# A change to a kernel

A Trainium2 kernel in Tile. Each change is traced through the code before it is run; then its result is given, and at the end why.

## The inputs

From the reference program:

~~~python
D_MODEL = 1024
BATCH = 1
SEQ = 512
DEPTH = 1
DEC_BATCH = 8
DEC_SEQ = 1
PAST_LEN = 4096
PAGE_SIZE = 128
W_A = D_MODEL
N_BLOCKS_A = 8
BLK_A = W_A // N_BLOCKS_A
CONV_A = 4
LRU_C = 8.0
W_B = D_MODEL // 2
CONV_B = 31
W_C = D_MODEL // 2
GS_C = 16
G_C = W_C // GS_C
P_C = 64
N_BRANCH = 3
IN_W = W_A + 2 * W_B + W_C + N_BRANCH * D_MODEL
D_FF = int(math.ceil(8 * D_MODEL / 3 / 256) * 256)
EPS = 1e-6
kernel_name = 'hybrid_rglru_conformer_s5_step'
~~~

The reference program's inputs, by name, type and shape:

~~~text
x_prompt: float32 [1, 512, 1024]
x_sample: float32 [8, 1, 1024]
state_lru_conv: float32 [1, 8, 3, 1024]
state_lru_h: float32 [1, 8, 1024]
state_cfm_conv: float32 [1, 8, 30, 512]
state_ssm_re: float32 [1, 8, 32, 64]
state_ssm_im: float32 [1, 8, 32, 64]
g_mix: float32 [1, 1024]
w_in: float32 [1, 1024, 5632]
w_conv_a: float32 [1, 4, 1024]
b_conv_a: float32 [1, 1024]
w_rg: float32 [1, 8, 128, 128]
b_rg: float32 [1, 1024]
w_ig: float32 [1, 8, 128, 128]
b_ig: float32 [1, 1024]
lam_a: float32 [1, 1024]
w_dw_b: float32 [1, 31, 512]
b_dw_b: float32 [1, 512]
ln_g_b: float32 [1, 512]
ln_b_b: float32 [1, 512]
lam_re: float32 [1, 32, 64]
lam_im: float32 [1, 32, 64]
log_dt: float32 [1, 32]
b_ssm_re: float32 [1, 32, 64, 16]
b_ssm_im: float32 [1, 32, 64, 16]
c_ssm_re: float32 [1, 32, 16, 64]
c_ssm_im: float32 [1, 32, 16, 64]
d_ssm: float32 [1, 512]
w_glu_c: float32 [1, 512, 512]
b_glu_c: float32 [1, 512]
b_gate: float32 [1, 3072]
w_pa: float32 [1, 1024, 1024]
w_pb: float32 [1, 512, 1024]
w_pc: float32 [1, 512, 1024]
w_out: float32 [1, 1024, 1024]
g_ffn: float32 [1, 1024]
w_ffn_in: float32 [1, 1024, 5632]
w_ffn_out: float32 [1, 2816, 1024]
g_final: float32 [1024]
~~~

## The kernel

This version passes the check below. Parts that the changes do not touch are left out, as marked.

~~~python
import math
from contextlib import ExitStack
import concourse.bass as bass
from concourse import mybir
from concourse.masks import make_identity
from concourse._compat import with_exitstack
F32 = mybir.dt.float32
F32R = mybir.dt.float32r
I32 = mybir.dt.int32
AF = mybir.ActivationFunctionType
ALU = mybir.AluOpType
PSUM = bass.MemoryType.PSUM
DRAM = bass.MemoryType.DRAM
PE = mybir.EngineType.PE
P = 128
NT = 520
HN = 260
# ... lines 18 to 21 left out
def hybrid_step(ctx: ExitStack, tc, a, o):
    nc = tc.nc
    V, S, G, T, Y = nc.vector, nc.scalar, nc.gpsimd, nc.tensor, nc.sync
    def dbg(name, ap):
        if DBG is not None:
            DBG(nc, name, ap)
    cst = ctx.enter_context(tc.tile_pool(name="cst", bufs=1))
    wp = ctx.enter_context(tc.tile_pool(name="wp", bufs=2))
    qp = ctx.enter_context(tc.tile_pool(name="qp", bufs=11))
    hp = ctx.enter_context(tc.tile_pool(name="hp", bufs=8))
    tp = ctx.enter_context(tc.tile_pool(name="tp", bufs=13))
    dr = ctx.enter_context(tc.tile_pool(name="dr", bufs=1, space=DRAM))
    pmm = ctx.enter_context(tc.tile_pool(name="pmm", bufs=3, space=PSUM))
    pms = ctx.enter_context(tc.tile_pool(name="pms", bufs=2, space=PSUM))
    ctx.enter_context(tc.manual_schedule(engines={PE}))
    uid = [0]
    def nm(s):
        uid[0] += 1
        return f"{s}_{uid[0]}"
    def qt(shape, dt=F32):
        return qp.tile(shape, dt, tag="q", name=nm("q"))
    def ht(shape, dt=F32):
        return hp.tile(shape, dt, tag="h", name=nm("h"))
    def tt(shape=(P, NT), dt=F32):
        return tp.tile(list(shape), dt, tag="t", name=nm("t"))
    def mm():
        return pmm.tile([P, 2, 512], F32, tag="mm", name=nm("mm"))
    def ms(shape=(P, 512)):
        return pms.tile(list(shape), F32, tag="ms", name=nm("ms"))
    def hv(t):
        return t.rearrange("p (h n) -> p h n", h=2)
    def pv(t):
        return hv(t)[:, :, 0:256]
    def sv(t):
        return hv(t)[:, :, 256:HN]
# ... lines 57 to 60 left out
    def evs(ps):
        return ps[:, :, 256:HN]
    def b3(x, n):
        return x.unsqueeze(2).to_broadcast([x.shape[0], x.shape[1], n])
    ident = cst.tile([P, P], F32, name="ident")
    make_identity(nc, ident)
    eps_t = cst.tile([P, 1], F32, name="eps_t")
    V.memset(eps_t, EPS)
    zero_t = cst.tile([P, 1], F32, name="zero_t")
    V.memset(zero_t, 0.0)
    xin = [qt([P, 2, 1024]) for _ in range(2)]
    for t in range(4):
        Y.dma_start(xin[t // 2][:, t % 2, :], a["x_prompt"][0, t * P:(t + 1) * P, :])
    xs_in = ht([8, 1024])
    S.dma_start(xs_in, a["x_sample"][:, 0, :])
# ... lines 76 to 106 stand in the diff
        for d in range(nd):
            Y.dma_start(raw[:, d * st:(d + 1) * st, :],
                        src[(k0 + d * st) * P:(k0 + (d + 1) * st) * P, c0:c0 + ncol].rearrange("(k p) c -> p k c", p=P))
        return raw
    def wsplit(raw, nk, nd=1, alt=False):
        if alt:
            hi, lo = ht([P, nk, P], F32R), ht([P, nk, P], F32R)
        else:
            hi = wp.tile([P, nk, P], F32R, tag="whi", name=nm("whi"))
            lo = wp.tile([P, nk, P], F32R, tag="wlo", name=nm("wlo"))
        st = nk // nd
        for d in range(nd):
            sl = slice(d * st, (d + 1) * st)
            S.activation(hi[:, sl], raw[:, sl], AF.Copy)
            V.tensor_tensor(lo[:, sl], raw[:, sl], hi[:, sl].bitcast(F32), op=ALU.subtract)
        return hi, lo
    pend = {}
    def wcol(src, key, c, nk, k0=0, pair=True, nd=1, alt=False):
        with tc.high_priority():
            if not pair:
                return wsplit(wload(src, c * P, nk, P, k0), nk)
            if (key, c) not in pend:
                raw = wload(src, c * P, nk, 2 * P, k0, nd)
# ... lines 130 to 132 left out
    def prod(ps, w, xk, first=True, last=True):
# ... lines 134 to 137 left out
    def prod1(ps, wh, wl, xh, xl, first, last):
        for i, (w, x) in enumerate(((wh, xh), (wh, xl), (wl, xh))):
            for h in range(2):
                T.matmul(ps[:, h, 0:HN], w, x[:, h * HN:(h + 1) * HN], start=first and i == 0, stop=last and i == 2)
    def split(src, hi, lo, eng=None):
        S.activation(hi, src, AF.Copy)
        (eng or V).tensor_tensor(lo, src, hi.bitcast(F32), op=ALU.subtract)
    ss = cst.tile([P, 5], F32, name="ss")
    V.memset(ss, 1.0)
    for t in range(4):
        x_t = xin[t // 2][:, t % 2, :]
        junk = ht([P, 1024])
        if t % 2 == 0:
            S.activation(junk, x_t, AF.Square, accum_out=ss[:, t:t + 1])
        else:
            V.scalar_tensor_tensor(junk, x_t, 1.0, x_t, op0=ALU.mult, op1=ALU.mult, accum_out=ss[:, t:t + 1])
    junk = ht([P, 1024])
    S.activation(junk[0:8, :], xs_in, AF.Square, accum_out=ss[0:8, 4:5])
# ... lines 156 to 167 stand in the diff
        return vec[:, 0, k * 4 + t:k * 4 + t + 1]
    xT_d = dr.tile([P, 8, NT], F32, name="xT_d")
    hh = [qt([P, 4, NT], F32R) for _ in range(2)]
    hl = [qt([P, 4, NT], F32R) for _ in range(2)]
    hx = [(hh[k // 4][:, k % 4, :], hl[k // 4][:, k % 4, :]) for k in range(8)]
    psx = ms((P, 72))
    for k in range(8):
        T.transpose(psx[:, k * 8:(k + 1) * 8], xs_in[:, k * P:(k + 1) * P], ident[0:8, 0:8])
    T.matmul(psx[:, 64:72], rstd[0:8, 4:5].to_broadcast([8, P]), ident[0:8, 0:8], start=True, stop=True)
    xsT = cst.tile([P, 72], F32, name="xsT")
    S.activation(xsT, psx, AF.Copy)
    psr = ms()
    for t in range(4):
        T.matmul(psr[:, t * P:(t + 1) * P], rstd[:, t:t + 1].to_broadcast([P, P]), ident, start=True, stop=True)
    R = tt()
    V.tensor_copy(pv(R), psr.rearrange("p (h n) -> p h n", h=2))
    V.tensor_copy(sv(R), xsT[:, 64:72].rearrange("p (h n) -> p h n", h=2))
    w_in = a["w_in"][0]
# ... lines 186 to 205 stand in the diff
        d = udein[:, ct, 8:520].rearrange("p (j h m) -> p h j m", j=4, h=2)
        for h in range(2):
            src = ps[:, h, 0:256].rearrange("p (m j) -> p j m", j=4)
            if h == 0:
                S.activation(d[:, h], src, AF.Copy)
            else:
                V.tensor_copy(d[:, h], src)
        S.activation(udein[:, ct, 0:8].rearrange("p (h n) -> p h n", h=2), evs(ps), AF.Copy)
# ... lines 214 to 219 stand in the diff
    evac_uc(3, ps)
    dbg("udein", udein)
    ud_d = dr.tile([4, P, 528], F32, name="ud_d")
    for ct in range(4):
        Y.dma_start(ud_d[ct], udein[:, ct, :])
    def exp_acc(out, x, shape, sl):
        k = cst.tile(shape, F32, name=nm("ek"))
        xx = cst.tile(shape, F32, name=nm("ex"))
        r = cst.tile(shape, F32, name=nm("er"))
        p = cst.tile(shape, F32, name=nm("ep"))
        ki = cst.tile(shape, I32, name=nm("ei"))
# ... lines 231 to 234 left out
        V.tensor_scalar(k, k, MG, None, op0=ALU.subtract)
# ... lines 236 to 240 left out
        V.tensor_scalar(k, k, 127.0, 8388608.0, op0=ALU.add, op1=ALU.mult)
        V.tensor_copy(ki, k)
        V.scalar_tensor_tensor(out, p, 1.0, ki.bitcast(F32), op0=ALU.add, op1=ALU.mult)
# ... lines 244 to 247 left out
    ps = ms((P, 48))
# ... lines 249 to 254 left out
        sn[name] = cst.tile([P, n], F32, name="s_" + name)
        return sn[name]
    def tmul(out, x, y):
        V.tensor_tensor(out, x, y, op=ALU.mult)
# ... lines 259 to 265 left out
    V.tensor_scalar(n_, n_, MG, None, op0=ALU.subtract)
# ... lines 267 to 274 left out
    S.activation(sin, r_, AF.Sin, bias=zero_t)
    S.activation(cos, r_, AF.Sin, bias=zero_t, scale=0.5)
    V.scalar_tensor_tensor(cos, cos, -2.0, cos, op0=ALU.mult, op1=ALU.mult)
    V.tensor_scalar(cos, cos, 1.0, None, op0=ALU.add)
# ... lines 279 to 288 left out
        V.tensor_tensor(o_r, t1, t2, op=ALU.subtract)
        V.tensor_tensor(o_i, t3, t4, op=ALU.add)
# ... lines 291 to 297 left out
    V.tensor_tensor(den, t1, t2, op=ALU.add)
# ... lines 299 to 302 left out
    V.tensor_tensor(t1, t1, t2, op=ALU.add)
# ... lines 304 to 306 left out
    V.tensor_tensor(t1, t1, t2, op=ALU.subtract)
# ... lines 308 to 318 left out
    cP = cstf[:, 1024:2048].rearrange("p (r s c) -> p r s c", r=2, s=16)
    v2 = cst.tile([P, 2, 16, 8], F32, name="v2")
    tw = [tt([P, 16, 8]) for _ in range(2)]
    def table(tab, n, br, bi):
# ... lines 323 to 325 left out
        while m < n:
            xr, xi = tab[:, 0, :, 0:m], tab[:, 1, :, 0:m]
            u, w_ = tw[0][:, :, 0:m], tw[1][:, :, 0:m]
# ... lines 329 to 331 left out
            G.tensor_tensor(w_, xi, Bi, op=ALU.mult)
            G.tensor_tensor(yr, u, w_, op=ALU.subtract)
            G.tensor_tensor(u, xr, Bi, op=ALU.mult)
            G.tensor_tensor(w_, xi, Br, op=ALU.mult)
            G.tensor_tensor(yi, u, w_, op=ALU.add)
            m *= 2
            cmul(br, bi, br, bi, br, bi)
    def unit(r, i):
        tmul(t1, r, r)
        tmul(t2, i, i)
        V.tensor_tensor(t1, t1, t2, op=ALU.add)
        V.tensor_scalar(t1, t1, -0.5, 1.5, op0=ALU.mult, op1=ALU.add)
        tmul(r, r, t1)
        tmul(i, i, t1)
    unit(ph[:, 0], ph[:, 1])
# ... lines 347 to 352 stand in the diff
    G.tensor_tensor(bt[1], braw[:, 1], b3(qq[:, 1], 16), op=ALU.mult)
    G.tensor_tensor(bb[:, 0], bt[0], bt[1], op=ALU.subtract)
    G.tensor_tensor(bt[0], braw[:, 1], b3(qq[:, 0], 16), op=ALU.mult)
    G.tensor_tensor(bt[1], braw[:, 0], b3(qq[:, 1], 16), op=ALU.mult)
    G.tensor_tensor(bb[:, 1], bt[0], bt[1], op=ALU.add)
    ps = ms((P, 4, P))
    for ri in range(2):
        for hf in range(2):
            T.transpose(ps[:, ri * 2 + hf, :], craw[:, ri, hf, :], ident)
    V.tensor_copy(cT.rearrange("p r s c -> p (r s c)"), ps.rearrange("p a b -> p (a b)"))
    G.memset(cP, 0.0)
    for q in range(2):
        pr, cc = slice(64 * q, 64 * q + 64), slice(16 * q, 16 * q + 16)
        G.tensor_copy(cP[pr, 0, :, cc], cT[pr, 0])
        G.tensor_scalar(cP[pr, 1, :, cc], cT[pr, 1], -1.0, 0.0, op0=ALU.mult, op1=ALU.add)
    s0 = cst.tile([P, 2, 16, 8], F32, name="s0")
    def load_s0():
        rows = tt([P, 2, P])
        for ri, n in enumerate(("state_ssm_re", "state_ssm_im")):
            Y.dma_start(rows[:, ri, :], a[n][0].rearrange("b (s q) p -> (b s) (q p)", q=2))
        ps = ms((P, 2, P))
        for ri in range(2):
# ... lines 375 to 379 left out
    def c_pool(ct):
        d = st_c.setdefault(ct, {})
        s_ = slice(4 * ct, 4 * ct + 4)
        eb = d["eb"] = ht([P, 2, 4, P])
        ebv = eb.rearrange("p r q (k c) -> p r q k c", k=4)
        G.memset(eb, 0.0)
        for q in range(2):
            pr, cc = slice(64 * q, 64 * q + 64), slice(16 * q, 16 * q + 16)
            for ri in range(2):
                G.tensor_copy(ebv[pr, ri, :, 0, cc], bb[pr, ri, s_])
        def pwb(ri, k0, k1):
            x = pw[:, ri, s_, k0:k1]
            return x.unsqueeze(3).to_broadcast([P, 4, k1 - k0, 16])
        def kb(x, k):
            return x.unsqueeze(2).to_broadcast([P, 4, k, 16])
        u, w_ = tt([P, 4, 3, 16]), tt([P, 4, 3, 16])
# ... lines 396 to 408 stand in the diff
        def f1(ri):
            return v1[:, ri, s_].unsqueeze(2).to_broadcast([P, 4, 8, 16])
        def f2(ri):
            return v2[:, ri, s_].unsqueeze(3).to_broadcast([P, 4, 8, 16])
        u, w_ = tt([P, 4, 8, 16]), tt([P, 4, 8, 16])
        G.tensor_tensor(u, f1(0), f2(0), op=ALU.mult)
        G.tensor_tensor(w_, f1(1), f2(1), op=ALU.mult)
        G.tensor_tensor(wv[:, 0], u, w_, op=ALU.subtract)
        u, w_ = tt([P, 4, 8, 16]), tt([P, 4, 8, 16])
        G.tensor_tensor(u, f1(0), f2(1), op=ALU.mult)
        G.tensor_tensor(w_, f1(1), f2(0), op=ALU.mult)
        G.tensor_tensor(wv[:, 1], u, w_, op=ALU.add)
        rho = d["rho"] = tt([P, 4, P])
        G.tensor_copy(rho, b3(rho4[:, s_], P))
        G.memset(rho[:, :, 0:1], 0.0)
    def c_pool2(ct):
        d = st_c[ct]
        s_ = slice(4 * ct, 4 * ct + 4)
        ca = d["ca"] = ht([P, 2, 4, P])
        cav = ca.rearrange("p r q (j c) -> p r q j c", j=4)
        G.memset(ca, 0.0)
        def pwb(ri):
            return pw[:, ri, s_, :].unsqueeze(3).to_broadcast([P, 4, 4, 16])
        def kb(x):
            return x.unsqueeze(2).to_broadcast([P, 4, 4, 16])
        def halves(dst, x, y, op):
# ... lines 435 to 443 stand in the diff
        halves(cav[:, 0], u, w_, ALU.subtract)
        u, w_ = tt([P, 4, 4, 16]), tt([P, 4, 4, 16])
        G.tensor_tensor(u, pwb(0), kb(cT[:, 1, s_]), op=ALU.mult)
        G.tensor_scalar(u, u, -1.0, 0.0, op0=ALU.mult, op1=ALU.add)
        G.tensor_tensor(w_, pwb(1), kb(cT[:, 0, s_]), op=ALU.mult)
        halves(cav[:, 1], u, w_, ALU.subtract)
    def c_prep(ct):
        d = st_c[ct]
        eb = d["eb"]
        ebt = d["ebt"] = ht([P, 2, 4, P])
        for ri in range(2):
            ps = ms((P, 4, P))
            for q in range(4):
                T.transpose(ps[:, q, :], eb[:, ri, q, :], ident)
            S.activation(ebt[:, ri], ps, AF.Copy)
        ps = ms((P, P))
        for ri in range(2):
            for q in range(4):
                T.matmul(ps[32 * q:32 * q + 32, :], cP[:, ri, 4 * ct + q, :], eb[:, ri, q, :], start=ri == 0, stop=ri == 1)
        m3 = tt([P, 96 + P])
# ... lines 464 to 468 left out
        ps = ms((P, 4, P))
        for j in range(4):
            z = 32 * (3 - j)
            T.transpose(ps[:, j, :], m3[:, 96 - z:96 - z + P], ident)
# ... lines 473 to 476 left out
        dv = ud_d[ct].rearrange("(q c) n -> c q n", q=4)
        for k in range(4):
            c0 = 8 + (3 - k) * P
            lo, hi = (8, 144) if k == 0 else (0, 136) if k == 3 else (8, 136)
            Y.dma_start(u4[32 * k:32 * k + 32, :, lo:hi], dv[:, :, c0 + lo - 8:c0 + hi - 8])
    def c_in(ct):
# ... lines 483 to 492 stand in the diff
                T.matmul(ps[:, q // 2, (q % 2) * 136:(q % 2) * 136 + 136], d["ebt"][:, ri, q, :], d["u4"][:, q, 8:144],
                         start=True, stop=True)
            S.activation(e[:, ri].rearrange("p (a b) n -> p a (b n)", a=2), ps[:, :, 0:272], AF.Copy)
        wr, wi = d["wt"][:, 0], d["wt"][:, 1]
        cs = d["cs"] = ht([P, 2, 4, 137])
        er, ei = e[:, 0, :, 0:P], e[:, 1, :, 0:P]
        m1, m2, m3, m4 = (tt([P, 4, P]) for _ in range(4))
        tmul(m1, er, wr)
        tmul(m2, ei, wi)
        tmul(m3, ei, wr)
        tmul(m4, er, wi)
        V.tensor_tensor(m1, m1, m2, op=ALU.add)
        V.tensor_tensor(m3, m3, m4, op=ALU.subtract)
        for x in (m1, m3):
            xf = x.rearrange("p s n -> p (s n)")
            V.tensor_tensor_scan(xf, d["rho"].rearrange("p s n -> p (s n)"), xf, 0.0, op0=ALU.mult, op1=ALU.add)
        n1, n2, n3, n4 = (tt([P, 4, P]) for _ in range(4))
        tmul(n1, m1, wr)
        tmul(n2, m3, wi)
        tmul(n3, m3, wr)
        tmul(n4, m1, wi)
        V.tensor_tensor(cs[:, 0, :, 9:137], n1, n2, op=ALU.subtract)
        V.tensor_tensor(cs[:, 1, :, 9:137], n3, n4, op=ALU.add)
        for ri in range(2):
            G.memset(cs[:, ri, :, 8:9], 0.0)
            G.tensor_copy(cs[:, ri, :, 0:8], s0[:, ri, s_])
            G.tensor_copy(pend_s[:, ri, s_], cs[:, ri, :, 136])
        p1, p2 = tt([P, 4, 8]), tt([P, 4, 8])
        ar_, ai_ = b3(pw[:, 0, s_, 0], 8), b3(pw[:, 1, s_, 0], 8)
        snv = snew[:, :, :, s_].rearrange("p r b s -> p r s b")
        for ri, op in ((0, ALU.subtract), (1, ALU.add)):
            G.tensor_tensor(p1, ar_, s0[:, ri, s_], op=ALU.mult)
            G.tensor_tensor(p2, ai_, s0[:, 1 - ri, s_], op=ALU.mult)
# ... lines 526 to 535 stand in the diff
            base = 8 - (n - P)
            col = 0 if j == 0 else 136 if j == 1 else (j - 2) * P
            for i in range(3):
                for q in range(4):
                    if i == 0:
                        lh, rh = d["m"][:, j, 32 * q:32 * q + 32], d["u4"][:, q, base:base + n]
# ... lines 542 to 548 stand in the diff
                j = 2 * b + jj
                c0 = 8 if j == 0 else 136 if j == 1 else (j - 2) * P
                V.scalar_tensor_tensor(yv[:, j], udein[:, ct, 8 + j * P:8 + (j + 1) * P].rearrange("p (h m) -> p h m", h=2),
                                       vb("d_ssm", ct), ps[:, b, c0:c0 + P].rearrange("p (h m) -> p h m", h=2),
                                       op0=ALU.mult, op1=ALU.add)
        V.scalar_tensor_tensor(sv(y), udein[:, ct, 0:8].rearrange("p (h n) -> p h n", h=2), vb("d_ssm", ct),
                               ps[:, 0, 0:8].rearrange("p (h n) -> p h n", h=2), op0=ALU.mult, op1=ALU.add)
# ... lines 556 to 566 stand in the diff
            prod(ps, w, xk)
# ... lines 568 to 575 stand in the diff
    fin_a = cst.tile([P, 160], F32, name="fin_a")
    def a_states():
        rows = tt([96, 2, P])
        for i in range(2):
            Y.dma_start(rows[:, i, :], a["state_lru_conv"][0, 4 * i:4 * i + 4].rearrange("b k (t p) -> (b k t) p", p=P))
        rh = tt([64, P])
        Y.dma_start(rh, a["state_lru_h"][0].rearrange("b (t p) -> (b t) p", p=P))
        ps = ms((P, 2, 96))
        for i in range(2):
            T.transpose(ps[:, i, :], rows[:, i, :], ident[0:96, 0:96])
        for t in range(8):
            dst = uext[t // 4][:, t % 4, 515:547].rearrange("p (i b k) -> p i b k", i=2, k=4)
            src = ps.rearrange("p i (b k t) -> p t i b k", b=4, k=3)
            for i in range(2):
                V.tensor_copy(dst[:, i, :, 0:3], src[:, t, i])
        for x in uext:
            G.memset(x[:, :, 0:3], 0.0)
        ps = ms((P, 64))
# ... lines 594 to 596 left out
        z, e_, w1, w2 = (cst.tile([P, 8], F32, name=nm("sp")) for _ in range(4))
        V.tensor_scalar(z, lam, -1.0, None, op0=ALU.mult)
        V.tensor_tensor(z, z, lam, op=ALU.min)
        exp_acc(e_, z, [P, 8], slice(0, P))
        V.tensor_scalar(w1, e_, 2.0, None, op0=ALU.add)
# ... lines 602 to 607 left out
        V.scalar_tensor_tensor(z, z, 1.0, w1, op0=ALU.add, op1=ALU.mult)
        V.tensor_scalar(w1, lam, -1.0, 0.0, op0=ALU.mult, op1=ALU.max)
        V.scalar_tensor_tensor(w1, z, 2.0, w1, op0=ALU.mult, op1=ALU.add)
        V.tensor_scalar(spa, w1, 8.0, None, op0=ALU.mult)
    spn = cst.tile([P, 8], F32, name="spn")
    sph = cst.tile([P, 8], F32, name="sph")
    def a_in(t):
        w = wcol(w_in, "in", t, 8)
        ps = mm()
        prod(ps, w, hx)
        u = uext[t // 4][:, t % 4, :]
        S.activation(u[:, 3:515].rearrange("p (h n) -> p h n", h=2), evp(ps), AF.Copy)
        S.activation(u[:, 515:547].rearrange("p (h b k) -> p h b k", h=2, k=4)[:, :, :, 3], evs(ps), AF.Copy)
    a_st = {}
    def a_conv(t):
        u = uext[t // 4][:, t % 4, :]
        c0 = tp.tile([P, 544], F32, tag="tx", name=nm("tx"), bufs=1)
        S.activation(c0, u[:, 0:544], AF.Identity, bias=vb("b_conv_a", t), scale=vb("w_conv_a", t))
        for k in (1, 2):
            V.scalar_tensor_tensor(c0, u[:, k:k + 544], vb("w_conv_a", 8 * k + t), c0, op0=ALU.mult, op1=ALU.add)
        c = tt()
        V.scalar_tensor_tensor(pv(c), u[:, 3:515].rearrange("p (h n) -> p h n", h=2), vb("w_conv_a", 24 + t),
                               c0[:, 0:512].rearrange("p (h n) -> p h n", h=2), op0=ALU.mult, op1=ALU.add)
        def sm(x):
            return x.rearrange("p (h b k) -> p h b k", h=2, k=4)[:, :, :, 0]
        V.scalar_tensor_tensor(sv(c), u[:, 515:547].rearrange("p (h b k) -> p h b k", h=2, k=4)[:, :, :, 3],
                               vb("w_conv_a", 24 + t),
                               c0[:, 512:544].rearrange("p (h b k) -> p h b k", h=2, k=4)[:, :, :, 3],
                               op0=ALU.mult, op1=ALU.add)
        chh, chl = tt(dt=F32R), tt(dt=F32R)
        split(c, chh, chl)
        G.tensor_copy(fin_a[:, 0:24].rearrange("p (k t) -> p t k", k=3)[:, t], u[:, 512:515])
        G.tensor_copy(fin_a[:, 24:88].rearrange("p (b t) -> p t b", b=8)[:, t],
                      u[:, 515:547].rearrange("p (b k) -> p b k", k=4)[:, :, 3])
        a_st[t] = (c, chh, chl)
    wrg = {}
    def a_gates(t):
        if t % 2 == 0:
            with tc.high_priority():
                raw, hi, lo = tt([P, 2, 2, P]), tt([P, 2, 2, P], F32R), tt([P, 2, 2, P], F32R)
                for i, n in enumerate(("w_rg", "w_ig")):
                    Y.dma_start(raw[:, i], a[n][0, t:t + 2].rearrange("h i j -> i h j"))
                split(raw, hi, lo)
                wrg["w"] = hi, lo
        hi, lo = wrg["w"]
        c, chh, chl = a_st[t]
        res = []
        for i, b in enumerate(("b_rg", "b_ig")):
            ps = mm()
            prod1(ps, hi[:, i, t % 2, :], lo[:, i, t % 2, :], chh, chl, True, True)
            g = tt()
            S.activation(hv(g), ev(ps), AF.Sigmoid, bias=vb(b, t))
            res.append(g)
        a_st[t] = (c, *res)
    ya = {}
    def a_rec(pair):
# ... lines 664 to 674 left out
        for t in ts_:
# ... lines 676 to 679 left out
            tmul(s, s, ig)
            hs = cst.tile([P, 8], F32, name=nm("hs"))
            hsv = hs.rearrange("p (h n) -> p h n", h=2)
            h0v = h0.rearrange("p (h b t) -> p t h b", h=2, t=8)[:, t]
            V.tensor_tensor(hsv, sv(aa), h0v, op=ALU.mult)
            V.tensor_tensor(hsv, hsv, sv(s), op=ALU.add)
            y = uext[t // 4][:, t % 4, 0:NT]
            V.tensor_tensor_scan(y[:, 0:256], aa[:, 0:256], s[:, 0:256], 0.0, op0=ALU.mult, op1=ALU.add)
            V.tensor_tensor_scan(y[:, HN:HN + 256], aa[:, HN:HN + 256], s[:, HN:HN + 256], y[:, 255:256],
                                 op0=ALU.mult, op1=ALU.add)
            V.tensor_copy(sv(y), hsv)
            G.tensor_copy(fin_a[:, 88 + t:89 + t], y[:, 515:516])
            G.tensor_copy(fin_a[:, 96:160].rearrange("p (b t) -> p t b", b=8)[:, t], hs)
# ... lines 693 to 704 stand in the diff
    def b_states():
        for i in range(2):
            rows = tt([120, 512])
            Y.dma_start(rows, a["state_cfm_conv"][0, 4 * i:4 * i + 4].rearrange("b k c -> (b k) c"))
            ps = ms((P, 4, 120))
            for t in range(4):
                T.transpose(ps[:, t, :], rows[:, t * P:(t + 1) * P], ident[0:120, 0:120])
            for t in range(4):
                dst = gext[t // 2][:, t % 2, 542 + 124 * i:542 + 124 * (i + 1)].rearrange("p (b k) -> p b k", k=31)
                S.activation(dst[:, :, 0:30], ps[:, t, :].rearrange("p (b k) -> p b k", k=30), AF.Copy)
        for x in gext:
            G.memset(x[:, :, 0:30], 0.0)
    def b_in(t):
        w2 = wcol(w_in, "in", 12 + t, 8)
        ps2 = mm()
        prod(ps2, w2, hx)
        sg = tt()
        S.activation(hv(sg), ev(ps2), AF.Sigmoid, bias=zero_t)
        return sg
    def b_in1(t, sg):
        w1 = wcol(w_in, "in", 8 + t, 8)
        ps1 = mm()
        prod(ps1, w1, hx)
        g = gext[t // 2][:, t % 2, :]
        V.tensor_tensor(g[:, 30:542].rearrange("p (h n) -> p h n", h=2), evp(ps1), pv(sg), op=ALU.mult)
        V.tensor_tensor(g[:, 542:790].rearrange("p (h b k) -> p h b k", h=2, k=31)[:, :, :, 30], evs(ps1), sv(sg), op=ALU.mult)
        G.tensor_copy(fin_b[:, 0:120].rearrange("p (k t) -> p t k", t=4)[:, t], g[:, 512:542])
        G.tensor_copy(fin_b[:, 120:152].rearrange("p (b t) -> p t b", b=8)[:, t],
                      g[:, 542:790].rearrange("p (b k) -> p b k", k=31)[:, :, 30])
    cbt = {}
    def b_conv(t):
# ... lines 736 to 741 left out
        pr = tt([P, 8, 31])
# ... lines 743 to 746 left out
        V.tensor_scalar(sv(acc), sv(acc), wdw(31, t), None, op0=ALU.add)
        S.activation(pv(acc), win(0), AF.Identity, bias=wdw(31, t), scale=wdw(0, t))
# ... lines 749 to 758 left out
        V.tensor_tensor(s, xs[0], xs[1], op=ALU.add)
        G.tensor_tensor(u, xs[2], xs[3], op=ALU.add)
        V.tensor_tensor(s, s, u, op=ALU.add)
        return s
    def b_ln():
        acc = cbt["acc"]
        xs = [acc[:, t, :] for t in range(4)]
        ps = mm()
        colsum(sum4(xs), ps)
        sq = [tt() for _ in range(4)]
        for t in range(4):
            V.tensor_tensor(hv(xs[t]), hv(xs[t]), ev(ps), op=ALU.subtract)
            S.activation(sq[t], xs[t], AF.Square)
        ps = mm()
        colsum(sum4(sq), ps)
        rs = tt()
        S.activation(hv(rs), ev(ps), AF.Sqrt, bias=eps_t)
        V.reciprocal(rs, rs)
        yh, yl = qt([P, 4, NT], F32R), qt([P, 4, NT], F32R)
        for t in range(4):
            (V if t % 2 == 0 else G).tensor_tensor(xs[t], xs[t], rs, op=ALU.mult)
            S.activation(xs[t], xs[t], AF.Silu, bias=vec[:, 1, VB["ln_b_b"] + t:VB["ln_b_b"] + t + 1],
                         scale=vec[:, 1, VB["ln_g_b"] + t:VB["ln_g_b"] + t + 1])
            dbg(f"yb_{t}", xs[t])
            split(xs[t], yh[:, t, :], yl[:, t, :])
        return [(yh[:, t, :], yl[:, t, :]) for t in range(4)]
    def gate(br, cts, dst):
        for c in cts:
            w = wcol(w_in, "in", 20 + 8 * br + c, 8)
# ... lines 788 to 866 stand in the diff
            w = wcol(a[wname][0], wname, c, nk)
            ps = mm()
            prod(ps, w, xk)
            m = acc[c // 4][:, c % 4, :]
            if g is None:
                V.tensor_tensor(hv(m), ev(ps), hv(m), op=ALU.mult)
            else:
                gt = g[c // 4][:, c % 4, :]
# ... lines 875 to 887 stand in the diff
    ml = [qt([P, 4, NT], F32R) for _ in range(2)]
    for c, m in proj("w_pb", 4, yb, gb, mg):
        split(m, mh[c // 4][:, c % 4, :], ml[c // 4][:, c % 4, :])
        dbg(f"mg_{c}", m)
    mx = [(mh[k // 4][:, k % 4, :], ml[k // 4][:, k % 4, :]) for k in range(8)]
    x2 = [qt([P, 4, NT]) for _ in range(2)]
    for i in range(2):
        Y.dma_start(x2[i], xT_d[:, 4 * i:4 * i + 4, :])
    fh = [qt([P, 4, NT], F32R) for _ in range(2)]
    fl = [qt([P, 4, NT], F32R) for _ in range(2)]
    V.memset(ones_t, 1.0 / 1024)
    ssum = tt()
    for c in range(8):
        w = wcol(a["w_out"][0], "w_out", c, 8)
        ps = mm()
        prod(ps, w, mx)
        xc = x2[c // 4][:, c % 4, :]
        V.tensor_tensor(hv(xc), ev(ps), hv(xc), op=ALU.add)
        hi, lo = fh[c // 4][:, c % 4, :], fl[c // 4][:, c % 4, :]
        S.activation(hi, xc, AF.Copy, scale=vb("g_ffn", c))
        V.scalar_tensor_tensor(lo, xc, vb("g_ffn", c), hi.bitcast(F32), op0=ALU.mult, op1=ALU.subtract)
# ... lines 909 to 919 left out
    def store_states():
        def put(src, n, dsts):
# ... lines 922 to 925 left out
            for r0, r1, dst in dsts:
                Y.dma_start(dst, st[r0:r1, :])
# ... lines 928 to 936 left out
            (0, 16, o["p_ssm_re"][0, 0].rearrange("(s q) p -> s (q p)", q=2)),
            (16, 32, o["p_ssm_im"][0, 0].rearrange("(s q) p -> s (q p)", q=2))])
        for ri, n in enumerate(("s_ssm_re", "s_ssm_im")):
# ... lines 940 to 947 stand in the diff
        act = {}
        for f in range(f0, f1, 2):
            i = (f - f0) // 2
            if i < 4 - half:
                ah, al = ht([P, 2, NT], F32R), ht([P, 2, NT], F32R)
            elif i == 4 - half:
                ah4, al4 = qt([P, 4, NT], F32R), qt([P, 4, NT], F32R)
# ... lines 955 to 958 left out
            for j in range(2):
# ... lines 960 to 962 left out
                if half == 0 and f == 0 and j == 0:
# ... lines 964 to 970 left out
                sils.append(sl)
            for j in range(2):
# ... lines 973 to 977 left out
                tmul(up, up, sils[j])
                split(up, ah[:, j, :], al[:, j, :])
                act[f + j] = (ah[:, j, :], al[:, j, :])
            if half == 0 and f == 2:
                store_states()
        nk = f1 - f0
        if half == 1:
# ... lines 985 to 990 stand in the diff
            for j in range(2):
# ... lines 992 to 1019 stand in the diff
    V.reciprocal(rf, rf)
    for t in range(4):
        x_t = xo[t // 2][:, t % 2, :]
# ... lines 1023 to 1026 left out
        Y.dma_start(o["y_prompt"][0, t * P:(t + 1) * P, :], x_t)
    G.tensor_scalar(xso, xso, rf[0:8, 4:5], 0.0, op0=ALU.mult, op1=ALU.add)
    S.dma_start(o["y_sample"][:, 0, :], xso)
_INS = ["x_prompt", "x_sample", "state_lru_conv", "state_lru_h", "state_cfm_conv", "state_ssm_re", "state_ssm_im",
        "g_mix", "w_in", "w_conv_a", "b_conv_a", "w_rg", "b_rg", "w_ig", "b_ig", "lam_a", "w_dw_b", "b_dw_b",
        "ln_g_b", "ln_b_b", "lam_re", "lam_im", "log_dt", "b_ssm_re", "b_ssm_im", "c_ssm_re", "c_ssm_im", "d_ssm",
        "w_glu_c", "b_glu_c", "b_gate", "w_pa", "w_pb", "w_pc", "w_out", "g_ffn", "w_ffn_in", "w_ffn_out", "g_final"]
# ... lines 1034 to 1048 left out
    for name, shape in _OUTS:
# ... lines 1050 to 1054 left out
~~~

## The check

Each version is built for the chip and then run in the instruction-level simulator with its race detector on. The run must end, and the outputs must be finite and agree with the reference within bounds. A version can fail by a data race, a semaphore race, a deadlock, NaN or inf, wrong values, a read of memory that it has not written, or a refusal by the build. The simulator fills memory that was never written with NaN and refuses most reads of bytes that still belong to an earlier tile. Tile gives a tile its slot at its first write; tiles of one tag take their slots in the order in which the code first writes them, while other ready work may be reordered; a deadlock over slots is found when the kernel is built.

## Change 1, to the kernel above

~~~diff
--- before.py
+++ after.py
@@ -76,31 +76,31 @@
     vrow = tt([P, 2, P])
     VB = {}
     at = 0
-    for name, n in (("g_mix", 8), ("b_conv_a", 8), ("w_conv_a", 32), ("b_rg", 8), ("b_ig", 8), ("lam_a", 8),
-                    ("ln_g_b", 4), ("ln_b_b", 4), ("d_ssm", 4), ("b_glu_c", 4), ("b_gate", 24), ("g_ffn", 8)):
-        VB[name] = at
-        src = a[name][0]
-        src = src.rearrange("k (t p) -> (k t) p", p=P) if name == "w_conv_a" else src.rearrange("(t p) -> t p", p=P)
-        S.dma_start(vrow[at:at + n, 1, :], src)
-        at += n
-    NVB = at
     srow = cst.tile([48, P], F32, name="srow")
     ldt = cst.tile([48, 2], F32, name="ldt")
+    def vload(names, eng):
+        nonlocal at
+        for name in names:
+            src = a[name][0]
+            src = (src.rearrange("k (t p) -> (k t) p", p=P) if name.startswith("w_conv") else
+                   src.rearrange("(t p) -> t p", p=P))
+            VB[name] = at
+            eng.dma_start(vrow[at:at + src.shape[0], 1, :], src)
+            at += src.shape[0]
+    vload(("g_mix",), S)
     S.dma_start(ldt[32:48, :], a["log_dt"][0].rearrange("(s q) -> s q", q=2))
     S.dma_start(srow[0:16, :], a["lam_re"][0].rearrange("(s q) p -> s (q p)", q=2))
     S.dma_start(srow[16:32, :], a["lam_im"][0].rearrange("(s q) p -> s (q p)", q=2))
-    S.dma_start(vrow[0:124, 0, :], a["w_dw_b"][0].rearrange("k (t p) -> (k t) p", p=P))
-    S.dma_start(vrow[124:128, 0, :], a["b_dw_b"][0].rearrange("(t p) -> t p", p=P))
+    vload(("b_conv_a", "w_conv_a", "b_rg", "b_ig", "lam_a", "ln_g_b", "ln_b_b", "d_ssm", "b_glu_c", "b_gate", "g_ffn"), G)
+    NVB = at
     craw = tt([P, 2, 2, P])
     for ri, n in enumerate(("c_ssm_re", "c_ssm_im")):
         for hf in range(2):
             for q in range(2):
-                S.dma_start(craw[:, ri, hf, q * 64:(q + 1) * 64],
-                            a[n][0].rearrange("(h s q) c p -> h q (s c) p" if False else "(h s q) c p -> h q s c p",
-                                              h=2, q=2)[hf, q])
-    braw = tt([P, 2, 16, 16])
-    for ri, n in enumerate(("b_ssm_re", "b_ssm_im")):
-        S.dma_start(braw[:, ri], a[n][0].rearrange("(s q) p c -> (q p) s c", q=2))
+                G.dma_start(craw[:, ri, hf, q * 64:(q + 1) * 64],
+                            a[n][0].rearrange("(h s q) c p -> h q s c p", h=2, q=2)[hf, q])
+    G.dma_start(vrow[0:124, 0, :], a["w_dw_b"][0].rearrange("k (t p) -> (k t) p", p=P))
+    G.dma_start(vrow[124:128, 0, :], a["b_dw_b"][0].rearrange("(t p) -> t p", p=P))
     def wload(src, c0, nk, ncol, k0=0, nd=1):
         raw = wp.tile([P, nk, ncol], F32, tag="wraw", name=nm("wraw"), bufs=3)
         st = nk // nd
@@ -156,12 +156,17 @@
     rstd = cst.tile([P, 5], F32, name="rstd")
     S.activation(rstd, ss, AF.Sqrt, bias=eps_t, scale=1.0 / 1024)
     V.reciprocal(rstd, rstd)
-    ps = ms((P, 2, P))
-    T.transpose(ps[:, 1, 0:NVB], vrow[0:NVB, 1, :], ident[0:NVB, 0:NVB])
-    T.transpose(ps[:, 0, :], vrow[:, 0, :], ident)
     vec = cst.tile([P, 2, P], F32, name="vec")
-    V.tensor_copy(vec[:, 1, 0:NVB], ps[:, 1, 0:NVB])
-    V.tensor_copy(vec[:, 0, :], ps[:, 0, :])
+    gmx = cst.tile([P, 8], F32, name="gmx")
+    ps = ms((P, 8))
+    T.transpose(ps, vrow[0:8, 1, :], ident[0:8, 0:8])
+    V.tensor_copy(gmx, ps)
+    def vec_t():
+        ps = ms((P, 2, P))
+        T.transpose(ps[:, 1, 0:NVB], vrow[0:NVB, 1, :], ident[0:NVB, 0:NVB])
+        T.transpose(ps[:, 0, :], vrow[:, 0, :], ident)
+        V.tensor_copy(vec[:, 1, 0:NVB], ps[:, 1, 0:NVB])
+        V.tensor_copy(vec[:, 0, :], ps[:, 0, :])
     def vb(name, i):
         return vec[:, 1, VB[name] + i:VB[name] + i + 1]
     def wdw(k, t):
@@ -186,20 +191,30 @@
     UC0 = 2048 // P
     uc_w = [wcol(w_in, "in", UC0 + c, 8, nd=2, alt=c == 0) for c in range(3)]
     uc_ps = [mm() for _ in range(3)]
-    for k in range(8):
+    hs_t = tt([P, 8, 8])
+    V.tensor_tensor(hs_t, xsT[:, 0:64].rearrange("p (k n) -> p k n", k=8),
+                    xsT[:, 64:72].unsqueeze(1).to_broadcast([P, 8, 8]), op=ALU.mult)
+    V.tensor_tensor(hs_t, hs_t, gmx.unsqueeze(2).to_broadcast([P, 8, 8]), op=ALU.mult)
+    def x_tr(k):
         psk = ms()
         for t in range(4):
             T.transpose(psk[:, t * P:(t + 1) * P], xin[t // 2][:, t % 2, k * P:(k + 1) * P], ident)
         pk = psk.rearrange("p (h n) -> p h n", h=2)
+        hf = tt()
+        G.tensor_copy(sv(hf), hs_t[:, k].rearrange("p (h n) -> p h n", h=2))
+        V.scalar_tensor_tensor(pv(hf), pk, gmx[:, k:k + 1], pv(R), op0=ALU.mult, op1=ALU.mult)
         xk = tt()
         S.activation(pv(xk), pk, AF.Copy)
         G.tensor_copy(sv(xk), xsT[:, k * 8:(k + 1) * 8].rearrange("p (h n) -> p h n", h=2))
-        hf = tt()
-        V.scalar_tensor_tensor(hf, xk, vb("g_mix", k), R, op0=ALU.mult, op1=ALU.mult)
+        Y.dma_start(xT_d[:, k, :], xk)
         split(hf, hx[k][0], hx[k][1], G if k % 2 else V)
-        Y.dma_start(xT_d[:, k, :], xk)
+    x_tr(0)
+    x_tr(1)
+    for k in range(8):
         for c in range(3):
             prod1(uc_ps[c], uc_w[c][0][:, k, :], uc_w[c][1][:, k, :], hx[k][0], hx[k][1], k == 0, k == 7)
+        if k < 6:
+            x_tr(k + 2)
     dbg("hh", hh[0].bitcast(F32)); dbg("hl", hl[0].bitcast(F32))
     udein = qt([P, 4, 528])
     def evac_uc(ct, ps):
@@ -214,6 +229,7 @@
         S.activation(udein[:, ct, 520:528].rearrange("p (h n) -> p h n", h=2), evs(ps), AF.Copy)
     for c in range(3):
         evac_uc(c, uc_ps[c])
+    vec_t()
     w = wcol(w_in, "in", UC0 + 3, 8, nd=2)
     ps = mm()
     prod(ps, w, hx)
@@ -347,6 +363,9 @@
     table(v1, 16, ph[:, 0], ph[:, 1])
     unit(ph[:, 0], ph[:, 1])
     table(v2, 8, ph[:, 0], ph[:, 1])
+    braw = tt([P, 2, 16, 16])
+    for ri, n in enumerate(("b_ssm_re", "b_ssm_im")):
+        G.dma_start(braw[:, ri], a[n][0].rearrange("(s q) p c -> (q p) s c", q=2))
     bb = tt([P, 2, 16, 16])
     bt = [tt([P, 16, 16]) for _ in range(2)]
     G.tensor_tensor(bt[0], braw[:, 0], b3(qq[:, 0], 16), op=ALU.mult)
@@ -396,13 +415,13 @@
         def halves(dst, k0, x, y, op):
             for q in range(2):
                 pr, cc = slice(64 * q, 64 * q + 64), slice(16 * q, 16 * q + 16)
-                G.tensor_tensor(dst[pr, :, k0:, cc], x[pr], y[pr], op=op)
-        G.tensor_tensor(u, pwb(0, 0, 3), kb(bb[:, 0, s_], 3), op=ALU.mult)
-        G.tensor_tensor(w_, pwb(1, 0, 3), kb(bb[:, 1, s_], 3), op=ALU.mult)
+                V.tensor_tensor(dst[pr, :, k0:, cc], x[pr], y[pr], op=op)
+        V.tensor_tensor(u, pwb(0, 0, 3), kb(bb[:, 0, s_], 3), op=ALU.mult)
+        V.tensor_tensor(w_, pwb(1, 0, 3), kb(bb[:, 1, s_], 3), op=ALU.mult)
         halves(ebv[:, 0], 1, u, w_, ALU.subtract)
         u, w_ = tt([P, 4, 3, 16]), tt([P, 4, 3, 16])
-        G.tensor_tensor(u, pwb(0, 0, 3), kb(bb[:, 1, s_], 3), op=ALU.mult)
-        G.tensor_tensor(w_, pwb(1, 0, 3), kb(bb[:, 0, s_], 3), op=ALU.mult)
+        V.tensor_tensor(u, pwb(0, 0, 3), kb(bb[:, 1, s_], 3), op=ALU.mult)
+        V.tensor_tensor(w_, pwb(1, 0, 3), kb(bb[:, 0, s_], 3), op=ALU.mult)
         halves(ebv[:, 1], 1, u, w_, ALU.add)
         wt = d["wt"] = ht([P, 2, 4, P])
         wv = wt.rearrange("p r s (c b) -> p r s c b", b=16)
@@ -435,9 +454,6 @@
             for q in range(2):
                 pr, cc = slice(64 * q, 64 * q + 64), slice(16 * q, 16 * q + 16)
                 G.tensor_tensor(dst[pr, :, :, cc], x[pr], y[pr], op=op)
-        def kp(ri):
-            x = cP[:, ri, s_, :]
-            return x.unsqueeze(2).to_broadcast([P, 4, 4, 32])
         u, w_ = tt([P, 4, 4, 16]), tt([P, 4, 4, 16])
         G.tensor_tensor(u, pwb(0), kb(cT[:, 0, s_]), op=ALU.mult)
         G.tensor_tensor(w_, pwb(1), kb(cT[:, 1, s_]), op=ALU.mult)
@@ -483,10 +499,6 @@
         d = st_c[ct]
         s_ = slice(4 * ct, 4 * ct + 4)
         e = d["e"] = ht([P, 2, 4, 136])
-        for half in range(2):
-            ps = ms((P, 2, 256))
-            for ri in range(2):
-                pass
         for ri in range(2):
             ps = mm()
             for q in range(4):
@@ -526,10 +538,14 @@
             G.tensor_tensor(p1, p1, p2, op=op)
             G.tensor_tensor(snv[:, ri], p1, e[:, ri, :, P:136], op=ALU.add)
     yg = {}
+    def h_pairs(n):
+        res = []
+        for _ in range(n):
+            yh, yl = ht([P, 2, NT], F32R), ht([P, 2, NT], F32R)
+            res += [(yh[:, i, :], yl[:, i, :]) for i in range(2)]
+        return res
     def c_out(ct):
         d = st_c[ct]
-        if "t" not in yg:
-            yg["t"] = qt([P, 4, NT])
         ps = mm()
         for j in range(4):
             n = 136 if j == 0 else P
@@ -542,7 +558,7 @@
                     else:
                         lh, rh = d["ca"][:, i - 1, q, 32 * j:32 * j + 32], d["cs"][:, i - 1, q, base:base + n]
                     T.matmul(ps[32 * q:32 * q + 32, j // 2, col:col + n], lh, rh, start=i == 0, stop=i == 2)
-        y = yg["t"][:, ct, :]
+        y = yg[ct] = tt() if ct == 0 else udein[:, ct - 1, 0:NT]
         yv = pv(y).rearrange("p h (m j) -> p j h m", j=4)
         for b in range(2):
             for jj in range(2):
@@ -556,11 +572,9 @@
         dbg(f"yc0_{ct}", y)
         S.activation(y, y, AF.Gelu_apprx_tanh, bias=zero_t)
     def c_glu():
-        y = yg["t"]
-        gh, gl = qt([P, 4, NT], F32R), qt([P, 4, NT], F32R)
+        xk = h_pairs(2)
         for k in range(4):
-            split(y[:, k, :], gh[:, k, :], gl[:, k, :])
-        xk = [(gh[:, k, :], gl[:, k, :]) for k in range(4)]
+            split(yg[k], *xk[k])
         for e_ in range(4):
             w = wcol(a["w_glu_c"][0], "glu", e_, 4)
             ps = mm()
@@ -568,8 +582,6 @@
             sg = tt()
             S.activation(hv(sg), ev(ps), AF.Sigmoid, bias=vb("b_glu_c", e_))
             yield e_, sg
-        ych, ycl = qt([P, 4, NT], F32R), qt([P, 4, NT], F32R)
-        yield ych, ycl
     uext = [qt([P, 4, 548]) for _ in range(2)]
     spa = cst.tile([P, 8], F32, name="spa")
     h0 = cst.tile([P, 64], F32, name="h0")
@@ -693,12 +705,9 @@
             dbg(f"ya_{t}", y)
             ya[t] = y
     def a_split():
-        res = []
-        for pair in range(4):
-            yh, yl = ht([P, 2, NT], F32R), ht([P, 2, NT], F32R)
-            for i in range(2):
-                split(ya[2 * pair + i], yh[:, i, :], yl[:, i, :])
-                res.append((yh[:, i, :], yl[:, i, :]))
+        res = h_pairs(4)
+        for t in range(8):
+            split(ya[t], *res[t])
         return res
     gext = [qt([P, 2, 1096]) for _ in range(2)]
     fin_b = cst.tile([P, 152], F32, name="fin_b")
@@ -788,79 +797,69 @@
             ps = mm()
             prod(ps, w, hx)
             S.activation(hv(dst[c // 4][:, c % 4, :]), ev(ps), AF.Sigmoid, bias=vb("b_gate", 8 * br + c))
+    def b_pair(t):
+        sg = b_in(t)
+        b_in1(t, sg)
+    def a_pair(p):
+        a_gates(2 * p)
+        a_gates(2 * p + 1)
+        a_rec(p)
+    def a_tile(t):
+        a_in(t)
+        a_conv(t)
+    c_pool(0)
+    b_states()
+    b_pair(0)
     a_states()
     V.tensor_scalar(spn, spa, -1.0, None, op0=ALU.mult)
     V.tensor_scalar(sph, spa, 0.5, None, op0=ALU.mult)
     load_s0()
-    c_pool(0)
-    a_in(0)
-    a_in(1)
+    b_pair(1)
     c_prep(0)
+    b_pair(2)
+    c_in(0)
     c_pool2(0)
-    a_conv(0)
-    a_conv(1)
-    a_in(2)
     c_pool(1)
-    a_in(3)
-    c_in(0)
-    a_gates(0)
-    a_gates(1)
-    a_rec(0)
-    a_in(4)
+    b_pair(3)
     c_prep(1)
-    c_pool2(1)
-    a_in(5)
+    a_tile(0)
     c_out(0)
     c_in(1)
-    a_conv(2)
-    a_conv(3)
-    a_in(6)
+    c_pool2(1)
     c_pool(2)
-    a_gates(2)
-    a_gates(3)
-    a_rec(1)
-    a_in(7)
+    a_tile(1)
+    a_tile(2)
+    c_prep(2)
+    a_tile(3)
     c_out(1)
-    b_states()
-    sg = b_in(0)
-    c_prep(2)
+    a_pair(0)
+    c_in(2)
     c_pool2(2)
-    b_in1(0, sg)
-    c_in(2)
-    a_conv(4)
-    a_conv(5)
-    sg = b_in(1)
     c_pool(3)
-    a_gates(4)
-    a_gates(5)
-    a_rec(2)
-    b_in1(1, sg)
+    a_tile(4)
     c_prep(3)
+    a_tile(5)
+    c_out(2)
+    c_in(3)
     c_pool2(3)
-    c_out(2)
-    sg = b_in(2)
-    c_in(3)
-    a_conv(6)
-    a_conv(7)
-    b_in1(2, sg)
-    sg = b_in(3)
-    a_gates(6)
-    a_gates(7)
-    a_rec(3)
-    b_in1(3, sg)
+    a_pair(1)
+    a_tile(6)
+    a_tile(7)
+    a_pair(2)
     c_out(3)
     mg = [qt([P, 4, NT]) for _ in range(2)]
+    gate(2, range(0, 1), mg)
+    a_pair(3)
     for t in range(4):
         b_conv(t)
-    gate(2, range(0, 4), mg)
-    glu = c_glu()
-    sgs = [next(glu) for _ in range(4)]
-    ych, ycl = next(glu)
-    for e_, sg in sgs:
-        y = yg["t"][:, e_, :]
-        tmul(sg, sg, y)
+    gate(2, range(1, 4), mg)
+    ycx = []
+    for e_, sg in c_glu():
+        if e_ % 2 == 0:
+            ycx += h_pairs(1)
+        tmul(sg, sg, yg[e_])
         dbg(f"yc_{e_}", sg)
-        split(sg, ych[:, e_, :], ycl[:, e_, :])
+        split(sg, *ycx[e_])
     gate(2, range(4, 8), mg)
     def proj(wname, nk, xk, g, acc):
         for c in range(8):
@@ -875,13 +874,14 @@
                 V.tensor_tensor(hv(gt), ev(ps), hv(gt), op=ALU.mult)
                 V.tensor_tensor(m, m, gt, op=ALU.add)
             yield c, m
-    for _ in proj("w_pc", 4, [(ych[:, k, :], ycl[:, k, :]) for k in range(4)], None, mg):
+    for _ in proj("w_pc", 4, ycx, None, mg):
         pass
     ga = [qt([P, 4, NT]) for _ in range(2)]
+    yax = a_split()
     gate(0, range(8), ga)
-    for _ in proj("w_pa", 8, a_split(), ga, mg):
+    yb = b_ln()
+    for _ in proj("w_pa", 8, yax, ga, mg):
         pass
-    yb = b_ln()
     gb = [qt([P, 4, NT]) for _ in range(2)]
     gate(1, range(8), gb)
     mh = [qt([P, 4, NT], F32R) for _ in range(2)]
@@ -940,8 +940,26 @@
             put(snew[:, ri].rearrange("p b s -> p (b s)"), 128, [(0, 128, o[n][0].rearrange("b (s q) p -> (b s) (q p)", q=2))])
         G.dma_start(o["s_lru_conv"][0, :, 0:2, :], a["state_lru_conv"][0, :, 1:3, :])
         G.dma_start(o["s_cfm_conv"][0, :, 0:29, :], a["state_cfm_conv"][0, :, 1:30, :])
-    xo = []
-    xso = None
+    def out_t(c):
+        xc = x2[c // 4][:, c % 4, :]
+        pst = ms((P, 4, P))
+        for t in range(4):
+            h = t // 2
+            T.transpose(pst[:, t, :], xc[:, h * HN + (t % 2) * P:h * HN + (t % 2) * P + P], ident)
+        cs_ = slice(c * P, (c + 1) * P)
+        for t in range(4):
+            jk = tt([P, P])
+            S.activation(jk, pst[:, t, :], AF.Square, accum_out=ssf[:, t, c:c + 1])
+        for i in range(2):
+            V.tensor_tensor(xo[i][:, :, cs_], pst[:, 2 * i:2 * i + 2, :],
+                            gfin[:, cs_].unsqueeze(1).to_broadcast([P, 2, P]), op=ALU.mult)
+        xsm = tt([P, 8])
+        G.tensor_copy(xsm.rearrange("p (h n) -> p h n", h=2), sv(xc))
+        pst = ms((P, P))
+        T.transpose(pst[0:8, :], xsm, ident)
+        jk = tt([P, P])
+        S.activation(jk[0:8, :], pst[0:8, :], AF.Square, accum_out=ssf[0:8, 4, c:c + 1])
+        V.tensor_tensor(xso[:, cs_], pst[0:8, :], gfin[0:8, cs_], op=ALU.mult)
     ssf = cst.tile([P, 5, 8], F32, name="ssf")
     V.memset(ssf, 0.0)
     for half, (f0, f1) in enumerate(((0, 12), (12, 22))):
@@ -985,6 +1003,7 @@
             gfin = ht([P, 1024])
             Y.dma_start(gfin, a["g_final"].partition_broadcast(P))
             xo = [qt([P, 2, 1024]) for _ in range(2)]
+            xso = ht([8, 1024])
         for c in range(8):
             w = [wcol(w_fo, "fo", c, nk // 2, k0=f0 + j * (nk // 2), pair=False) for j in range(2)]
             ps = mm()
@@ -992,28 +1011,11 @@
                 prod(ps, w[j], [act[f0 + j * (nk // 2) + k] for k in range(nk // 2)], first=j == 0, last=j == 1)
             xc = x2[c // 4][:, c % 4, :]
             V.tensor_tensor(hv(xc), ev(ps), hv(xc), op=ALU.add)
-            if half == 0:
-                continue
-            if xso is None:
-                xso = ht([8, 1024])
-            pst = ms((P, 4, P))
-            for t in range(4):
-                h = t // 2
-                T.transpose(pst[:, t, :], xc[:, h * HN + (t % 2) * P:h * HN + (t % 2) * P + P], ident)
-            cs_ = slice(c * P, (c + 1) * P)
-            for t in range(4):
-                jk = tt([P, P])
-                S.activation(jk, pst[:, t, :], AF.Square, accum_out=ssf[:, t, c:c + 1])
-            for i in range(2):
-                V.tensor_tensor(xo[i][:, :, cs_], pst[:, 2 * i:2 * i + 2, :],
-                                gfin[:, cs_].unsqueeze(1).to_broadcast([P, 2, P]), op=ALU.mult)
-            xsm = tt([P, 8])
-            G.tensor_copy(xsm.rearrange("p (h n) -> p h n", h=2), sv(xc))
-            pst = ms((P, P))
-            T.transpose(pst[0:8, :], xsm, ident)
-            jk = tt([P, P])
-            S.activation(jk[0:8, :], pst[0:8, :], AF.Square, accum_out=ssf[0:8, 4, c:c + 1])
-            V.tensor_tensor(xso[:, cs_], pst[0:8, :], gfin[0:8, cs_], op=ALU.mult)
+            if half == 1:
+                if c > 0:
+                    out_t(c - 1)
+                if c == 7:
+                    out_t(7)
     rf = cst.tile([P, 5], F32, name="rf")
     V.tensor_reduce(rf, ssf, axis=mybir.AxisListType.X, op=ALU.add)
     S.activation(rf, rf, AF.Sqrt, bias=eps_t, scale=1.0 / 1024)
~~~

### Trace

1. Hunks in order.
 - Vector loads: `vload` on S, then G. `vrow`, `craw` (tag "t"), order of `VB`, and `NVB` are touched.
 - `gmx` and `vec_t`: one more "ms" tile, with the big transposes deferred.
 - `x_tr`: `hs_t`, `hf`, `xk` (tag "t"), software-pipelined by two.
 - `vec_t()` placed after `evac_uc` of 0..2.
 - `braw` load moved to after the tables (tag "t", G queue).
 - `c_pool`: six `u`/`w_`/`halves` sites move from G to V.
 - Dead `kp` and the dead loop in `c_in` removed.
 - `yg`: the q tile is replaced by one `tt()` for ct 0 and by `udein[:, ct - 1]` for 1..3. `c_glu` splits into h tiles through `h_pairs`.
 - `a_split` uses `h_pairs(4)`.
 - Main order rewritten with `b_pair`, `a_tile`, `a_pair`; `gate`, `b_ln`, `a_split` reordered.
 - Output tail: `out_t(c - 1)` delayed by one trip; `xso` allocated beside `xo`.

2. `vload`: are rows and offsets intact? g_mix takes 0..7. The second call adds 8+32+8+8+8+4+4+4+4+24+8 = 112, so `NVB` is 120, in the old order. `at` is a local of `hybrid_step`, so `nonlocal` resolves. The G DMAs write fp32 to fp32, and `vrow[0:124, 0]` and `vrow[124:128, 0]` are both written before `vec_t` reads them. Closed.

3. Is `vb` or `wdw` read before `vec_t()`? `x_tr` reads `gmx[:, k:k + 1]`. `gmx` comes from `T.transpose(ps, vrow[0:8, 1, :], ident[0:8, 0:8])`, whose rows 0..7 are g_mix. The printed `evac_uc` lines read neither. `c_out`, `a_conv` and the gates come later. Closed.

4. `x_tr` values: `hs_t` = x·rstd·g for the 8 sample columns. `sv(hf)` receives row k of it, and `pv(hf)` = psum·g·R, with one PSUM input on V, as allowed. Prologue: k = 0, 1. Trip k = 0 multiplies with `hx[0]`, then runs `x_tr(2)`; trip 5 runs `x_tr(7)`; trips 6 and 7 run none. Each `hx[k]` is written two trips ahead. "mm" holds `uc_ps` (3 of 3) and `x_tr` uses "ms", so no PSUM cycle appears.

5. `braw` and `c_pool` on V: `braw` is 512 floats, written before `bt[0]` reads it. The V operands have three free dims, for example [P,4,3,16], and `x[pr]`, `y[pr]` both start at partition 64q, so their quadrants match. Closed.

6. `yg` in `udein`: `c_out(1)` writes `udein[:, 0, 0:NT]`. Does anyone still need slice 0? `c_out(0)` read it earlier, and `ud_d[0]` was stored from it long before. `c_out(ct)` reads slice ct and writes ct-1, so the two stay disjoint. `yg[0]` is a `tt()`, so it holds one "t" slot from `c_out(0)` to `c_glu`.

7. Tag "h", 8 slots. After `c_in(0)`, `c_pool2(0)` and `c_pool(1)` the printed holders are `cs0`, `ca0`, `eb1`, `wt1`, plus `u4` and possibly `m` of ct 0, whose allocation lines are left out. `c_prep(1)` adds `ebt1` and its own `m` and `u4`, with `eb1` freed after its matmuls: at most 8. `c_out(0)` then frees up to four. `c_in(1)` follows it and fits.

8. Tag "t" has `bufs=13`. Which tiles are held across calls?
 - `bb = tt([P, 2, 16, 16])`: read by `c_pool(3)`, hence live until then.
 - `rho`: written in `c_pool(ct)`, last read by the scan in `c_in(ct)`.
 - `yg[0]`: step 6.
 - `a_conv(t)`: `c = tt()` and `chh, chl = tt(dt=F32R), tt(dt=F32R)`. The latter two are read by `prod1` in `a_gates(t)`, and `c` goes on in `a_st[t] = (c, *res)` to `a_rec`.

9. The new order by hand, counting only printed long-lived tiles.
 - After `a_tile(0)`: `bb`, `rho1`, c/chh/chl of 0 = 5.
 - `c_out(0)`: `yg[0]`, 6.
 - `c_in(1)`: its m1..m4 are transient, 10 at that point; n1..n4 make at most 14, but m2 and m4 free after the add and subtract. After it `rho1` is released: 5.
 - `c_pool2(1)`, `c_pool(2)`: transients, then `rho2`: 6.
 - `a_tile(1)`: 9. `a_tile(2)`: 12 (`bb`, `yg[0]`, `rho2`, nine conv tiles).
 - `c_prep(2)`: `m3 = tt([P, 96 + P])` is the 13th, released after its transposes.
 - `a_tile(3)`: `c` is the 13th tile. `chh` would be the 14th and `chl` the 15th.

10. Can any of the 13 be released before `chh` of tile 3 is written?
 - `bb` waits for `c_pool(3)`, which stands after `a_pair(0)` and itself writes new "t" tiles later in tag order.
 - `rho2` waits for `c_in(2)`, placed after `a_pair(0)`; its m1..m4 are later "t" first writes.
 - `yg[0]` waits for `c_glu`.
 - `chh`, `chl` of tiles 0..2 wait for `a_gates`. `a_gates(0)` first needs `raw, hi, lo = tt(...)`, three "t" tiles whose first writes follow those of `a_tile(3)` in code.
 - `c` of tiles 0..2 waits for `a_rec`, later still.
 So the slot for `chh` waits on a release that itself needs later slots of the same tag: a cycle. Freeing the ct 1 `m` at `c_out(1)`, if it is a "t" tile, does not help, since it was not counted.

11. Could the `high_priority` around the `raw, hi, lo` block break the cycle? Tiles of one tag are first written in code order, so these stay behind `chl` of tile 3. The old order never stacked this: it ran `a_conv(0)`, `a_conv(1)`, then `a_gates(0)`, `a_gates(1)` before `a_conv(2)`, six conv tiles at most, and `yg["t"]` sat in tag "q".

12. Remaining places. "q" near `mg[0]`: hh/hl 4, `udein`, uext 2, gext 2, `mg[0]` = 10; `cstf` and `acc` have unseen allocation lines. `a_split` takes all 8 "h" slots after `w_pc` has consumed `ycx` on PE: fine. `out_t`: trips 1..7 emit c-1, trip 7 also emits 7, so all eight run; `xso` is defined before them.

13. Ranking: values, coverage and engine legality hold where printed. The "t" tag needs 15 slots, against 13, by the end of `a_tile(3)`, from printed lines alone and on every schedule that keeps the tag order. The forecast is a slot deadlock found at build.

Verdict before the run: it deadlocks (chance of passing: 4 in 100).

### Result

The version deadlocked.

~~~text
DeadlockException: Deadlock detected!
Tile whi_362_2645 (needed by I-2647, InstActivation from kernel.py::120) is waiting for a slot of tag 'whi' of pool 'wp' (bufs=2); all of that tag's slots are held by whi_305_2273, whi_319_2380.
Tile t_256_2038 (needed by I-2040, InstActivation from kernel.py::143) is waiting for a slot of tag 't' of pool 'tp' (bufs=13); all of that tag's slots are held by t_194_1635, t_195_1638, t_196_1639, t_198_1693, t_228_1796, t_233_1858, t_234_1861, t_235_1862, t_241_1928, t_242_1931, t_243_1932, t_255_2035, t_75_769.
Tile wraw_432_3357 (needed by I-3358, InstDMACopy from kernel.py::108) is waiting for a slot of tag 'wraw' of pool 'wp' (bufs=3); all of that tag's slots are held by wraw_361_2643, wraw_394_2911, wraw_421_3235.
If the tiles on a line above must be live at the same time, raise bufs= for their tag or give some of them another tag.
  line 1053, in kernel: with tile.TileContext(nc) as tc:
~~~

## Trying a fix

Steps 9 and 10 found it. The waiting t_256_2038 is `chh` of tile 3. The thirteen holders are `bb` (likely t_75_769), `yg[0]`, `rho2`, nine conv tiles and `c` (t_255_2035). `a_pair(1)` and `a_pair(2)` repeat the slip: `yg[0]` plus twelve before `raw`.

~~~diff
--- before.py
+++ after.py
@@ -829,9 +829,10 @@
     c_pool(2)
     a_tile(1)
+    a_pair(0)
     a_tile(2)
     c_prep(2)
     a_tile(3)
     c_out(1)
-    a_pair(0)
+    a_pair(1)
     c_in(2)
     c_pool2(2)
@@ -843,8 +844,7 @@
     c_in(3)
     c_pool2(3)
-    a_pair(1)
+    a_pair(2)
     a_tile(6)
     a_tile(7)
-    a_pair(2)
     c_out(3)
     mg = [qt([P, 4, NT]) for _ in range(2)]
~~~

Each pair is now consumed before the next pair's conv tiles. `a_pair(0)` and `a_pair(1)` start over `bb`, `yg[0]` and `rho2`; six conv tiles, `hi`, `lo` and two gate outputs bring the count to exactly 13. `a_pair(2)` reaches at most 11. The margin is thin, and the left-out lines of `a_rec` likely add few tiles. Faults in later "q" and "h" use or in values could still appear, since no run got that far. Chance of passing: 80 in 100.

The patched version passed the check.

The run confirms that this order builds, finishes and agrees with the reference in the simulator; the patched version was not run on a chip. The patch cures the fault. No run tested any of the three moves alone. Two counts above need mending. In the order of change 1, `rho3` also stands until `c_in(3)`, so with `yg[0]` and twelve conv tiles the tiles due by the end of `a_tile(5)` are 14, and the cycle that `a_pair(1)` leaves is met at `chl` of tile 5, before `raw`. In the patched order, the second gate output of a tile is written after the last read of that tile's `chh` and `chl`, so the printed lines of `a_pair(0)` and `a_pair(1)` need 12 slots at once; 13 is an upper bound. It gives up the chance to run the conv tiles of the next pair ahead of the gates of the pair before. No further place to mend shows in the printed lines. That the left-out lines of `a_rec` add few tiles was a guess.

## Why change 1 failed

The deciding rule comes from the check's text: tiles of one tag are first written in code order, so a release that itself needs a later slot of the tag cannot serve an earlier tile. Before the change, gates 0 and 1 ran before `a_conv(2)`, so at most six conv tiles stood together, and `yg["t"]` lay in tag "q".

On a chip. The build stops while the instructions are being ordered, so no program exists and nothing reaches a chip.

The trace in hindsight. The forecast was right, and steps 9 and 10 decided it: their count agrees with the message. The result also settles step 11, since `high_priority` did not break the cycle. Steps 7 and 12 rested on left-out allocations. The build that stopped did not clear the later code, but the passing run of the patched version shows no slot deadlock in "h" or "q" and no wrong values. The trace stopped at the first cycle and did not count the later `a_pair(1)` and `a_pair(2)`, which had the same slip.

To carry over. When a change reorders calls that allocate from one shared tag, count the tiles held across calls at each point against `bufs`, and check whether the call that releases them must itself first write new tiles of that tag. Carry the count past the first cycle to the end of the order.
